# A change to a kernel

A Trainium2 kernel in Tile for eight cores. Each change is traced through the code before it is run; then its result is given, and at the end why.

## The reference

~~~python
import jax, jax.numpy as jnp
from jax import lax
import numpy as np
D_MODEL = 1024
BATCH = 1
SEQ = 1024
DEPTH = 2
CHUNK = 64
D_BRANCH = 768
N_BRANCH = 3
CONV_K = 31
GMLP_BLOCK = 128
GMLP_HEADS = 4
GMLP_HD = D_BRANCH // GMLP_HEADS
POOL_WINDOWS = (2, 4, 8, 16)
POOL_GROUPS = 4
POOL_GD = D_BRANCH // POOL_GROUPS
D_FF = 2 * D_MODEL
FFN_K = 3
EPS = 1e-6
OFF_CONV = 0
OFF_GMLP = 2 * D_BRANCH
OFF_POOL = 4 * D_BRANCH
OFF_GATE = 5 * D_BRANCH
N_IN = 5 * D_BRANCH + N_BRANCH * D_MODEL
kernel_name = "hybrid_conv_gmlp_pool_encoder"
def rmsnorm(x, g):
    xf = x.astype(jnp.float32)
    y = xf * lax.rsqrt(jnp.mean(xf * xf, axis=-1, keepdims=True) + EPS)
    return (y * g.astype(jnp.float32)).astype(x.dtype)
def layernorm(x, g, b):
    xf = x.astype(jnp.float32)
    mu = jnp.mean(xf, axis=-1, keepdims=True)
    var = jnp.mean(jnp.square(xf - mu), axis=-1, keepdims=True)
    y = (xf - mu) * lax.rsqrt(var + EPS)
    return (y * g.astype(jnp.float32) + b.astype(jnp.float32)).astype(x.dtype)
def dwconv_causal(x, w):
    k, c = w.shape
    filt = w.astype(x.dtype)[:, None, :]
    return lax.conv_general_dilated(
        x, filt, window_strides=(1,), padding=[(k - 1, 0)],
        dimension_numbers=("NWC", "WIO", "NWC"), feature_group_count=c)
def multiscale_pool(p, pool_w, pool_scale):
    b, s, _ = p.shape
    pf = p.astype(jnp.float32)
    c = jnp.cumsum(pf, axis=1)
    pos = (jnp.arange(s) + 1)[None, :, None]
    outs = []
    for g, w in enumerate(POOL_WINDOWS):
        cg = c[..., g * POOL_GD:(g + 1) * POOL_GD]
        prev = jnp.pad(cg[:, :-w], ((0, 0), (w, 0), (0, 0)))
        cnt = jnp.minimum(pos, w).astype(jnp.float32)
        outs.append((cg - prev) / cnt)
    pooled = (jnp.concatenate(outs, axis=-1) - pf).astype(p.dtype)
    pooled = pooled.reshape(b, s, POOL_GROUPS, POOL_GD)
    mixed = jnp.einsum("bsgc,gcd->bsgd", pooled, pool_w).reshape(b, s, D_BRANCH)
    return mixed * pool_scale
def hybrid_mixer(xn, w_in, b_in, conv_w, conv_ln_g, conv_ln_b, conv_proj,
                 gmlp_ln_g, gmlp_ln_b, gmlp_ws, gmlp_bs, gmlp_proj,
                 pool_w, pool_scale, pool_proj, w_out):
    b, s, _ = xn.shape
    z = xn @ w_in + b_in
    zc = z[..., OFF_CONV:OFF_GMLP]
    zg = z[..., OFF_GMLP:OFF_POOL]
    zp = z[..., OFF_POOL:OFF_GATE]
    zgate = z[..., OFF_GATE:]
    a = zc[..., :D_BRANCH] * jax.nn.sigmoid(zc[..., D_BRANCH:])
    a = dwconv_causal(a, conv_w)
    a = jax.nn.silu(layernorm(a, conv_ln_g, conv_ln_b))
    h_a = a @ conv_proj
    zg = jax.nn.gelu(zg)
    u, v = zg[..., :D_BRANCH], zg[..., D_BRANCH:]
    v = layernorm(v, gmlp_ln_g, gmlp_ln_b)
    v = v.reshape(b, s // GMLP_BLOCK, GMLP_BLOCK, GMLP_HEADS, GMLP_HD)
    blk = jnp.arange(GMLP_BLOCK) // CHUNK
    mask = (blk[None, :] <= blk[:, None]).astype(gmlp_ws.dtype)
    ws = gmlp_ws * mask[None]
    sv = jnp.einsum("hij,bnjhd->bnihd", ws, v) + gmlp_bs.T[:, :, None]
    h_b = (u * sv.reshape(b, s, D_BRANCH)) @ gmlp_proj
    h_c = multiscale_pool(zp, pool_w, pool_scale) @ pool_proj
    gates = jax.nn.sigmoid(zgate).reshape(b, s, N_BRANCH, D_MODEL)
    y = gates[..., 0, :] * h_a + gates[..., 1, :] * h_b + gates[..., 2, :] * h_c
    return y @ w_out
def conv_ffn(xn, w_up, ffn_conv_w, w_down):
    h = xn @ w_up
    h = dwconv_causal(h, ffn_conv_w)
    g, val = h[..., :D_FF], h[..., D_FF:]
    return (jax.nn.gelu(g) * val) @ w_down
def setup_float32(seed: int = 0) -> dict:
    key = jax.random.key(0)
    ks = iter(jax.random.split(key, 32))
    f32 = jnp.float32
    def nrm(shape, scale):
        return jax.random.normal(next(ks), shape, f32) * scale
    L = DEPTH
    return {
        "x": nrm((BATCH, SEQ, D_MODEL), 1.0),
        "attn_norm_g": 1.0 + nrm((L, D_MODEL), 0.02),
        "w_in": nrm((L, D_MODEL, N_IN), D_MODEL ** -0.5),
        "b_in": nrm((L, N_IN), 0.02),
        "conv_w": nrm((L, CONV_K, D_BRANCH), CONV_K ** -0.5),
        "conv_ln_g": 1.0 + nrm((L, D_BRANCH), 0.02),
        "conv_ln_b": nrm((L, D_BRANCH), 0.02),
        "conv_proj": nrm((L, D_BRANCH, D_MODEL), D_BRANCH ** -0.5),
        "gmlp_ln_g": 1.0 + nrm((L, D_BRANCH), 0.02),
        "gmlp_ln_b": nrm((L, D_BRANCH), 0.02),
        "gmlp_ws": nrm((L, GMLP_HEADS, GMLP_BLOCK, GMLP_BLOCK), GMLP_BLOCK ** -0.5),
        "gmlp_bs": 1.0 + nrm((L, GMLP_HEADS, GMLP_BLOCK), 0.02),
        "gmlp_proj": nrm((L, D_BRANCH, D_MODEL), D_BRANCH ** -0.5),
        "pool_w": nrm((L, POOL_GROUPS, POOL_GD, POOL_GD), POOL_GD ** -0.5),
        "pool_scale": 1.0 + nrm((L, D_BRANCH), 0.02),
        "pool_proj": nrm((L, D_BRANCH, D_MODEL), D_BRANCH ** -0.5),
        "w_out": nrm((L, D_MODEL, D_MODEL), D_MODEL ** -0.5),
        "ffn_norm_g": 1.0 + nrm((L, D_MODEL), 0.02),
        "w_up": nrm((L, D_MODEL, 2 * D_FF), D_MODEL ** -0.5),
        "ffn_conv_w": nrm((L, FFN_K, 2 * D_FF), FFN_K ** -0.5),
        "w_down": nrm((L, D_FF, D_MODEL), D_FF ** -0.5),
        "final_norm_g": 1.0 + nrm((D_MODEL,), 0.02),
    }
def reference_float32(x, attn_norm_g, w_in, b_in, conv_w, conv_ln_g, conv_ln_b, conv_proj,
              gmlp_ln_g, gmlp_ln_b, gmlp_ws, gmlp_bs, gmlp_proj,
              pool_w, pool_scale, pool_proj, w_out,
              ffn_norm_g, w_up, ffn_conv_w, w_down, final_norm_g):
    for l in range(DEPTH):
        h = rmsnorm(x, attn_norm_g[l])
        x = x + hybrid_mixer(h, w_in[l], b_in[l], conv_w[l], conv_ln_g[l], conv_ln_b[l],
                             conv_proj[l], gmlp_ln_g[l], gmlp_ln_b[l], gmlp_ws[l],
                             gmlp_bs[l], gmlp_proj[l], pool_w[l], pool_scale[l],
                             pool_proj[l], w_out[l])
        h = rmsnorm(x, ffn_norm_g[l])
        x = x + conv_ffn(h, w_up[l], ffn_conv_w[l], w_down[l])
    return rmsnorm(x, final_norm_g)
_first_inputs = setup_float32
def setup_float32(seed=0):
    import zlib
    import numpy as np
    out = dict(_first_inputs(seed))
    spreads = {}
    factors = {'b_in': 3.157,
     'conv_ln_g': 5.856,
     'conv_ln_b': 6.999,
     'gmlp_ln_g': 7.906,
     'gmlp_ln_b': 7.164,
     'gmlp_bs': 6.712,
     'pool_scale': 4.881,
     'ffn_norm_g': 3.073,
     'final_norm_g': 2.744}
    for name, (base, spread) in spreads.items():
        noise = np.random.default_rng([zlib.crc32(name.encode()), seed]).standard_normal(out[name].shape)
        drawn = base * np.exp(spread * noise) if base else spread * noise
        out[name] = __import__('jax').numpy.asarray(drawn.astype(out[name].dtype))
    for name, factor in factors.items():
        out[name] = (out[name] * factor).astype(out[name].dtype)
    return out
_narrow_inputs = setup_float32
def setup_float32(seed=0):
    out = dict(_narrow_inputs(seed))
    wider = {'conv_ln_g': 3.79,
     'conv_ln_b': 3.22,
     'gmlp_ln_g': 3.8,
     'gmlp_ln_b': 3.75,
     'gmlp_bs': 3.8,
     'pool_scale': 3.78,
     'final_norm_g': 3.08}
    for name, times in wider.items():
        mean = out[name].mean()
        out[name] = (mean + times * (out[name] - mean)).astype(out[name].dtype)
    return out
_drawn_inputs = setup_float32
def setup_float32(seed=0):
    import zlib
    import numpy as np
    out = dict(_drawn_inputs(seed))
    spreads = {}
    factors = {}
    for name, (base, spread) in spreads.items():
        noise = np.random.default_rng([zlib.crc32(name.encode()), seed]).standard_normal(out[name].shape)
        drawn = base * np.exp(spread * noise) if base else spread * noise
        out[name] = __import__('jax').numpy.asarray(drawn.astype(out[name].dtype))
    for name, factor in factors.items():
        out[name] = (out[name] * factor).astype(out[name].dtype)
    return out
def setup_inputs():
    return {k: jnp.asarray(v).astype(jnp.bfloat16) for k, v in setup_float32(0).items()}
def reference(**inputs):
    out = reference_float32(**{k: v.astype(jnp.float32) for k, v in inputs.items()})
    return jax.tree.map(lambda v: v.astype(jnp.bfloat16), out)
~~~

## The kernel

This version passes the check below. Parts that the changes do not touch are left out, as marked.

~~~python
import numpy as np
from concourse import bass, mybir
from concourse.libnrt import (
    PhysicalAddress,
    get_dma_mask_from_physical,
    logical_to_physical_core_id,
)
BF = mybir.dt.bfloat16
F32 = mybir.dt.float32
ALU = mybir.AluOpType
AF = mybir.ActivationFunctionType
ENG = mybir.EngineType
D = 1024
DB = 768
HB = 384
NT = 256
HALO = 32
# ... lines 18 to 23 left out
def _tables():
# ... lines 25 to 28 left out
    for r in range(8):
        q, hf = r // 2, r % 2
# ... lines 31 to 43 left out
def kernel(tc, ins, outs):
    nc = tc.nc
    out = outs[0]
    PE, V, A, G, SP = nc.tensor, nc.vector, nc.scalar, nc.gpsimd, nc.sync
# ... lines 48 to 51 left out
    with ExitStack() as es:
        cst = es.enter_context(tc.sbuf_pool(name="cst", bufs=1))
# ... lines 54 to 56 left out
        tmp = es.enter_context(tc.sbuf_pool(name="tmp", bufs=2))
# ... lines 58 to 62 left out
        fa = act.tile([128, 8, NT], BF, name="fa")
        xt = [fa[:].rearrange("p a b -> p (a b)")[:, i * D : (i + 1) * D] for i in range(2)]
        prg0 = act.tile([8, 128], BF, name="prg0")
        A.dma_start(out=prg0[:], in_=ins["attn_norm_g"][0].rearrange("(t p) -> t p", p=128))
        for i in range(2):
            (A if i else SP).dma_start(out=xt[i], in_=x[0, i * 128 : (i + 1) * 128, :])
        vp = [act.tile([128, 512], BF, name=f"vp{n}") for n in range(2)]
        V.memset(vp[0][:], 0.0)
        pid = nc.partition_id()
        hf = pid % 2
        op = 1 - hf
        xr = [act.tile([128, 4, NX], BF, name=f"xr{i}") for i in range(2)]
# ... lines 75 to 90 stand in the diff
        shared = [relb] + xr[:2] + hro[::2] + hrp[::2] + a2h + pbh + [dg] + vsr + csr + acr[:1] + gpr[:1] + yr[:1] + far[:1] + [fsr]
        cc = es.enter_context(
            tc.collective(
                replica_groups=[list(range(8))],
                shared_outs=[t[:] for t in shared],
# ... lines 96 to 98 left out
        es.enter_context(
            tc.manual_schedule(
                engines={ENG.PE, ENG.DVE, ENG.Activation, ENG.Pool, ENG.SP}
# ... lines 102 to 109 left out
        class Done:
# ... lines 111 to 113 left out
            def add(self, src, inc):
                if self.sem is None:
# ... lines 116 to 121 left out
            def flush(self):
                if self.sem is not None:
                    cc.wait_inc(self.sem, self.total, acquire_for_writing=self.srcs, block_collective=True)
                    self.sem = None
        def send(grp, dn):
# ... lines 127 to 133 left out
            for arm in tc.SwitchCoreId([ENG.Pool], n=256):
# ... lines 135 to 137 left out
                for (dst, src, tgt, eight), lsem in zip(grp, ls):
                    ph = logical_to_physical_core_id(base + tgt(r), arm.node_id_4, trn_type="TRN2")
# ... lines 140 to 146 left out
                    cc.remote_dma(dst, src, remote_sem=s, local_sem=lsem, pid=pa.pnc, routing_id=pa.rid, dma_engine_mask=mask)
            cc.wait_inc(s, sum(8 if e else 16 for *_, e in grp), acquire=[d for d, *_ in grp])
        dn_m, dn_y, dn_x, dn_f = Done(), Done(), Done(), Done()
        def send1(dst, src, dn, eight=False):
            send([(dst, src, peer, eight)], dn)
        def mm(ps, lhsT, rhs, start, stop):
            return PE.matmul(ps, lhsT=lhsT, rhs=rhs, start=start, stop=stop, skip_group_check=True)
        def pm():
            return pmm.tile([128, 512], F32, name="mm")
        def sm():
            return psm.tile([128, 512], F32, name="sm")
        def tf(n):
            return tfp.tile([128, NT], F32, name="tf")[:, 0:n]
        def tw():
            return twp.tile([128, 2, NX], F32, name="tw")
        flat = lambda t: t[:].rearrange("p a b -> p (a b)")
# ... lines 163 to 170 stand in the diff
        u = act.tile([128, 3, NT], BF, name="u")
        tg = act.tile([128, 12, NT], BF, name="tg")
# ... lines 173 to 186 stand in the diff
            def __init__(self):
                self.q = []
            def dma_start(self, **kw):
                self.q.append(kw)
            def go(self, n):
# ... lines 192 to 195 left out
        def params_g(l, eng):
            P = {}
            an = ins["attn_norm_g"][l]
            if l == 0:
                t = prg0
            else:
                t = act.tile([8, 128], BF, name=f"prg{l}")
                for o, hh in enumerate((hf, op)):
                    eng.dma_start(out=t[4 * o : 4 + 4 * o, :], in_=an[bass.ds(hh * 512, 512)].rearrange("(t p) -> t p", p=128))
            P["prg"] = t
            return P
        def params_g_fin(l):
            P = PRM[l]
            tpb = psm.tile([128, 1024], BF, name="sm")
            PE.transpose(tpb[:, 0:8], P["prg"][:], idb[0:8, 0:8])
            P["pg"] = act.tile([128, 8], F32, name=f"pg{l}")
            V.tensor_copy(out=P["pg"][:], in_=tpb[:, 0:8])
        def params_a(l, e1, e2, P):
            rows = prowa
# ... lines 215 to 222 stand in the diff
        def params_b(l, eng, P):
            bl = b_in[l]
            P["lngb"] = act.tile([128, 2, HB], BF, name=f"lngb{l}")
            eng.dma_start(out=bpt[:], in_=bl[bass.ds(4 * DB + hf * HB, HB)].partition_broadcast(128))
            eng.dma_start(out=bvt[:], in_=bl[bass.ds(3 * DB + hf * HB, HB)].partition_broadcast(128))
            rows = act.tile([128, 128], BF, name=f"prowb{l}")
            for j, key in enumerate(("conv_ln_g", "conv_ln_b")):
                for o, hh in enumerate((hf, op)):
                    eng.dma_start(out=rows[6 * j + 3 * o : 3 + 6 * j + 3 * o, :], in_=ins[key][l][bass.ds(hh * HB, HB)].rearrange("(t p) -> t p", p=128))
            eng.dma_start(out=rows[12:15, :], in_=ins["pool_scale"][l][bass.ds(hf * HB, HB)].rearrange("(t p) -> t p", p=128))
            for o, hh in enumerate((hf, op)):
                eng.dma_start(out=rows[15 + 4 * o : 19 + 4 * o, :], in_=ins["ffn_norm_g"][l][bass.ds(hh * 512, 512)].rearrange("(t p) -> t p", p=128))
            fw = ins["ffn_conv_w"][l].rearrange("a (s h c) -> (a s) h c", s=2, h=2)
            eng.dma_start(out=rows[23:71, :], in_=fw[:, bass.ds(hf, 1), :].rearrange("n h (t p) -> n (h t) p", p=128))
            for j, key in enumerate(("gmlp_ln_g", "gmlp_ln_b")):
                eng.dma_start(out=P["lngb"][:, j, :], in_=ins[key][l][bass.ds(hf * HB, HB)].partition_broadcast(128))
            P["bs"] = bst[l]
            eng.dma_start(out=P["bs"][:].rearrange("p h j -> p (h j)"), in_=ins["gmlp_bs"][l][bass.ds(hf * 2, 2), :].rearrange("h j -> (h j)").partition_broadcast(128))
            ws = act.tile([128, 2, 128], BF, name=f"ws{l}")
            eng.dma_start(out=ws[:], in_=ins["gmlp_ws"][l][bass.ds(hf * 2, 2), :, :].rearrange("h i j -> i h j"))
            P["wpm"] = wpt[l]
            pw = ins["pool_w"][l]
            eng.dma_start(out=P["wpm"][:, 0, 0:192], in_=pw[bass.ds(hf * 2, 1), 0:128, :].rearrange("g c d -> (g c) d"))
            eng.dma_start(out=P["wpm"][0:64, 1, 0:192], in_=pw[bass.ds(hf * 2, 1), 128:192, :].rearrange("g c d -> (g c) d"))
            eng.dma_start(out=P["wpm"][64:128, 1, 192:384], in_=pw[bass.ds(hf * 2 + 1, 1), 0:64, :].rearrange("g c d -> (g c) d"))
            eng.dma_start(out=P["wpm"][:, 2, 192:384], in_=pw[bass.ds(hf * 2 + 1, 1), 64:192, :].rearrange("g c d -> (g c) d"))
            P["raw"] = (rows, ws)
        def params_a_fin(l):
# ... lines 251 to 264 stand in the diff
            rows, ws = P["raw"]
            tpb = psm.tile([128, 1024], BF, name="sm")
            PE.transpose(tpb[:, 0:71], rows[0:71, :], idb[0:71, 0:71])
            for h in range(2):
                PE.transpose(tpb[:, 256 + 128 * h : 384 + 128 * h], ws[:, h, :], idb[:])
            pb = act.tile([128, 71], F32, name=f"ptb{l}")
            V.tensor_copy(out=pb[:], in_=tpb[:, 0:71])
            pbh = act.tile([128, 12], F32, name=f"ptbh{l}")
            V.tensor_scalar(out=pbh[:], in0=tpb[:, 0:12], scalar1=0.5, scalar2=None, op0=ALU.mult)
            wsT = act.tile([128, 2, 128], BF, name=f"wsT{l}")
            V.tensor_copy(out=wsT[:].rearrange("p a b -> p (a b)"), in_=tpb[:, 256:512])
            V.memset(wsT[64:128, :, 0:64], 0.0)
            P["pb"], P["pbh"], P["wsT"] = pb, pbh, wsT
        junk = flat(tg)
        idb = cst.tile([128, 128], BF, name="idb")
        G.memset(idb[:], 1.0)
# ... lines 281 to 287 stand in the diff
        wpt = [act.tile([128, 3, HB], BF, name=f"wpm{l}") for l in range(2)]
        for l in range(2):
            G.memset(wpt[l][:], 0.0)
        mask_ap = mask[:]
        pool_m = lambda n, g: tab[:, (n * 2 + g) * 144 : (n * 2 + g) * 144 + 128]
# ... lines 293 to 295 left out
        def half_load(t, src, c0, cols, kt, nat):
            hk = kt // 2
            if nat:
                if nat == 4:
                    hk //= 2
                for o in range(kt // hk):
                    SP.dma_start(out=t[:, o * hk : (o + 1) * hk, :], in_=src[o * hk * 128 : (o + 1) * hk * 128, bass.ds(c0, cols)].rearrange("(k p) c -> p k c", p=128))
                return
            for o, hh in enumerate((hf, op)):
# ... lines 305 to 308 left out
        def load_a(l, key, src, c0, kt, cols, nat=False):
# ... lines 310 to 313 left out
                        G.tensor_copy(out=t[:, kk, 0:1], in_=ones[:, 0:1]) if pace == "G" else A.copy(t[:, kk, 0:1], ones[:, 0:1])
# ... lines 315 to 317 left out
        def load_b(l, key, src, c0, nat=False, rows=None):
# ... lines 319 to 322 left out
                        G.tensor_copy(out=t[:, kk, 0:1], in_=ones[:, 0:1]) if pace == "G" else A.copy(t[:, kk, 0:1], ones[:, 0:1])
# ... lines 324 to 333 left out
        for l in range(2):
# ... lines 335 to 341 left out
            for n in range(6):
                load_b(l, ("g", n), wi, 5 * DB + (n // 2) * D + hf * 512 + (n % 2) * 256, nat)
            load_a(l, "pb", ins["gmlp_proj"][l], hf * 512, 6, 512)
            load_a(l, "pc", ins["pool_proj"][l], hf * 512, 6, 512)
            load_a(l, "pa", ins["conv_proj"][l], hf * 512, 6, 512)
            for n in range(2):
                load_b(l, ("wo", n), ins["w_out"][l], hf * 512 + n * 256)
            for a in range(4):
                for sec in range(2):
                    load_b(l, ("up", a, sec), ins["w_up"][l], sec * 2048 + hf * 1024 + a * 256)
            for o, hh in enumerate((hf, op)):
                for n in range(2):
                    load_b(l, ("dn", o, n), ins["w_down"][l], hf * 512 + n * 256, rows=hh * 1024)
        ia, ib = iter(QA), iter(QB)
        def nxt(it, n=1, pace=False):
            for _ in range(n):
                f = next(it, None)
# ... lines 359 to 370 stand in the diff
        params_a(0, SP, SP, PRM[0])
        SP.dma_start(out=tab[:], in_=tab_d[bass.ds(pid * 128, 128), :])
        nxt(ia, 2)
        xo = flat(sq)[:, 0:1024].rearrange("p (a b) -> p a b", a=2)
        for i in range(2):
            SP.dma_start(out=xo[:, i, :], in_=x[0, i * 128 : (i + 1) * 128, bass.ds(hf * 512, 512)])
        nxt(ia, 1)
        ones = cst.tile([128, 128], BF, name="ones")
        V.memset(ones[:], 1.0)
        mhalf = cst.tile([128, 4], F32, name="mhalf")
        V.memset(mhalf[:], -0.5)
        warm = cst.tile([128, 1], BF, name="warm")
        A.activation(warm[:], ones[:, 0:1], AF.Gelu_apprx_tanh)
        wps_ = pm()
        for _ in range(13):
            mm(wps_[:, 0:NT], vp[0][:, 0:128], vp[0][:, 0:NT], True, True)
        params_b(0, dq, PRM[0])
# ... lines 388 to 392 left out
        def bcast_col(ps, c0, vec, n, lo=0):
            dgt = dgp.tile([128, 128], BF, name="dgt")
            V.tensor_scalar(out=dgt[:], in0=idb[:], scalar1=vec, scalar2=None, op0=ALU.mult)
            mm(ps[:, c0 : c0 + n], ones[:], dgt[:, lo : lo + n], True, True)
        def rstd_bcast(r3, nh):
            bp = sm()
# ... lines 399 to 442 left out
        def split_stage(n, own, rest, nh, gn, xi, bpos, between=None):
# ... lines 444 to 451 left out
            else:
                diag(PRM[1], V, 2, (0, 1))
            st = sm()
            stat_mms(st, range(8), False, True)
            if nh:
                stat_mms(st, range(8), True, False)
            r3 = rstd_cols(st, 3 if nh else 2)
            for i in range(n):
                rest(i)
                if i == bpos:
                    rstd_bcast(r3, nh)
# ... lines 463 to 477 stand in the diff
        params_g_fin(0)
        for k0 in range(0, 8, 4):
            tps = []
            for k in range(k0, k0 + 4):
                tp = pmm.tile([128, 1024], BF, name="mm")
                for i in range(2):
                    PE.transpose(tp[:, i * 128 : (i + 1) * 128], xt[i][:, k * 128 : (k + 1) * 128], idb[:])
                tps.append(tp)
            for k in range(k0, k0 + 4):
                g = PRM[0]["pg"][:, k : k + 1]
                if k % 2:
                    A.mul(xg[:, k, 2:NX], tps[k - k0][:, 0:NT], g)
                else:
# ... lines 491 to 496 stand in the diff
        r3 = rstd_cols(ss, 2)
        G.tensor_copy(out=mask[:], in_=tab[:, 576:577])
        G.memset(ptok[:], 0.0)
# ... lines 500 to 505 stand in the diff
            order = [("z2", 0), ("z2", 1), ("z2", 2), ("z1", 0), ("z1", 1), ("z1", 2), ("p", 0), ("p", 1), ("u", 0), ("u", 1), ("u", 2)]
            places = [(0, 0), (1, 0), (2, 0), (0, 1), (1, 1), (2, 1), (3, 0), (4, 0), (5, 0), (5, 1), (6, 0)]
            def z_mm(i, k):
                nm, t = order[i]
                b, o = places[i]
                if nm == "p":
                    mm(banks[b][:, 0:HB], xg[:, k, 2 + t * 128 : 130 + t * 128], W["p"][:, k, :], k == 0, k == 7)
                else:
                    mm(banks[b][:, o * NT : (o + 1) * NT], W[nm][:, k, t * 128 : (t + 1) * 128], xg[:, k, 2:NX], k == 0 and o == 0, k == 7)
# ... lines 515 to 526 left out
            else:
                def z_between():
                    nxt(ia, 1, True)
                    nxt(ib, 4, True)
                    for g in (4, 5):
                        diag(P, G, g)
# ... lines 533 to 537 left out
            rbw = rb[:, 2:NX].unsqueeze(1).to_broadcast([128, 2, NT])
            def bank_evac(b):
                e = tw()[:, :, 0:NT]
                V.tensor_tensor(out=e, in0=banks[b][:].rearrange("p (a b) -> p a b", a=2), in1=rbw, op=ALU.mult)
                return e
            def z_act(t, e):
                th, z1 = tf(NT), tf(NT)
# ... lines 545 to 557 stand in the diff
            def u_act(t, src):
                A.activation(u[:, t, :], src, AF.Gelu_apprx_tanh, bias=pta[:, 6 + t : 7 + t])
            def make_h():
                for k in range(8):
                    V.tensor_tensor(out=h[:, k, 2:NX], in0=xg[:, k, 2:NX], in1=rb[:, 2:NX], op=ALU.mult)
            z0 = z_act(0, bank_evac(0))
            z1 = z_act(1, bank_evac(1))
            if l:
# ... lines 566 to 569 left out
                z_fin(0, z0)
                z_fin(1, z1)
                z_fin(2, z2)
            else:
                z_fin(0, z0)
# ... lines 575 to 580 stand in the diff
            e3 = bank_evac(5)
            u_act(0, e3[:, 0, :])
            u_act(1, e3[:, 1, :])
            e4 = tf(NT)
            V.tensor_tensor(out=e4, in0=banks[6][:, 0:NT], in1=rb[:, 2:NX], op=ALU.mult)
            u_act(2, e4)
# ... lines 587 to 598 stand in the diff
                params_a(1, dq, dq, PRM[1])
                params_b(1, dq, PRM[1])
                dq.go(4)
            vst = tmp.tile([128, 4], F32, name="vst")
            for n in range(2):
                ps = pm()
                for k in range(8):
                    mm(ps[:, 0:HB], xg[:, k, 2 + n * 128 : 2 + (n + 1) * 128], W["v"][:, k, :], k == 0, k == 7)
                V.scalar_tensor_tensor(out=vg[n][:], in0=ps[:, 0:HB], scalar=r3[:, n : n + 1], in1=bvt[:], op0=ALU.mult, op1=ALU.add)
                A.activation(vg[n][:], vg[n][:], AF.Gelu_apprx_tanh, accum_out=vst[:, 2 * n : 2 * n + 1])
                A.activation(flat(csq)[:, n * HB : (n + 1) * HB], vg[n][:], AF.Square, accum_out=vst[:, 2 * n + 1 : 2 * n + 2])
# ... lines 610 to 612 left out
            dq.go(4)
            if l == 0:
                diag(PRM[0], G, 2)
                diag(PRM[0], V, 3)
                diag(PRM[0], V, 4)
# ... lines 618 to 624 stand in the diff
                    nxt(ib, 1)
                    dq.go(5)
                    if i == 1:
# ... lines 628 to 634 stand in the diff
                for k in range(8):
                    mm(ps[:, 0:NT], W["g", n][:, k, t * 128 : (t + 1) * 128], h[:, k, 2:NX], k == 0, k == 7)
                if l == 0 and i in (1, 3, 5):
                    nxt(ib)
                A.activation(tg[:, i, :], ps[:, 0:NT], AF.Tanh, bias=ptah[:, 15 + i : 16 + i], scale=0.5)
            for i in range(6):
                gate(i)
                if l == 0 and i < 4:
                    tp = pmm.tile([128, 1024], BF, name="mm")
                    for o in range(2):
                        PE.transpose(tp[:, o * 128 : (o + 1) * 128], xo[:, o, i * 128 : (i + 1) * 128], idb[:])
                    A.copy(xres[:, i, :], tp[:, 0:NT])
            if l == 0:
                params_b_fin(0)
            ptb, pth = P["pb"], P["pbh"]
            vt = tmp.tile([128, 2, 2], F32, name="vt")
            V.tensor_tensor(out=vt[:].rearrange("p a b -> p (a b)"), in0=vst[:], in1=vsr[l][:], op=ALU.add)
            vrs = tmp.tile([128, 2, 2], F32, name="vrs")
            ln_small(vrs, vt, DB, (lambda: diag(PRM[0], V, 5)) if l == 0 else None)
            for n in range(2):
                vh = tmp.tile([128, HB], BF, name="vh")
                V.tensor_scalar(out=vh[:], in0=vg[n][:], scalar1=vrs[:, n, 0:1], scalar2=vrs[:, n, 1:2], op0=ALU.mult, op1=ALU.add)
                V.tensor_tensor(out=vh[:], in0=vh[:], in1=P["lngb"][:, 0, :], op=ALU.mult)
                V.tensor_tensor(out=vp[n][:, 0:192], in0=vh[:, 0:192], in1=P["lngb"][:, 1, 0:192], op=ALU.add)
                V.tensor_tensor(out=vp[n][:, 320:512], in0=vh[:, 192:384], in1=P["lngb"][:, 1, 192:384], op=ALU.add)
            seg = {0: [(slice(0, 128), 0)], 1: [(slice(128, 256), 0), (slice(256, 384), 1)], 2: [(slice(384, 512), 1)]}
            for t in range(3):
                ps = pm()
                for n in range(2):
                    before = ptok[:, 0, :] if n else pbh[l][:]
                    for i, (c, g) in enumerate(seg[t]):
                        mm(ps[:, n * 128 : (n + 1) * 128], ptok[:, n, c], pool_m(n, g), i == 0, False)
                    for i, (c, g) in enumerate(seg[t]):
                        mm(ps[:, n * 128 : n * 128 + 16], before[:, c], pool_p(n, g), False, i == len(seg[t]) - 1)
# ... lines 669 to 683 stand in the diff
            gate(6)
            if l:
# ... lines 686 to 698 stand in the diff
            wsT = P["wsT"]
            for t in range(3):
                ps = pm()
                for n in range(2):
                    o = ps[:, n * 128 : (n + 1) * 128]
                    if t == 0:
                        parts = [(vp[n][:, 0:128], 0)]
                    elif t == 1:
                        parts = [(vp[n][:, 128:256], 0), (vp[n][:, 256:384], 1)]
                    else:
                        parts = [(vp[n][:, 384:512], 1)]
                    for i, (lt, hd) in enumerate(parts):
                        mm(o, lt, wsT[:, hd, :], i == 0, i == len(parts) - 1)
                gb = tf(NT)
                for p, hd in {0: ((slice(0, 128), 0),), 1: ((slice(0, 64), 0), (slice(64, 128), 1)), 2: ((slice(0, 128), 1),)}[t]:
                    np_ = p.stop - p.start
                    V.tensor_tensor(out=gb[p, :].rearrange("p (n j) -> p n j", n=2), in0=ps[p, 0:NT].rearrange("p (n j) -> p n j", n=2), in1=P["bs"][p, hd, :].unsqueeze(1).to_broadcast([np_, 2, 128]), op=ALU.add)
# ... lines 716 to 725 stand in the diff
                for k in ks:
                    mm(ps[:, 0:NT], P["wpm"][:, k, t * 128 : (t + 1) * 128], pl[:, k, :], k == ks[0], k == ks[-1])
                A.mul(gps[:, 3 + t, :], ps[:, 0:NT], ptb[:, 12 + t : 13 + t])
            send1(gpr[l][:, 3:6, :], gps[:, 3:6, :], dn_m)
            if l:
                rel = cc.sems[sem_i[0]]
                sem_i[0] += 1
                lsem = dn_m.add(rels[:], 7 * 8)
                for arm in tc.SwitchCoreId([ENG.Pool], n=256):
                    r = arm.logical % 8
                    me = int(arm) % 128
                    for d in range(1, 8):
                        ph = logical_to_physical_core_id(arm.logical - r + (r + d) % 8, arm.node_id_4, trn_type="TRN2")
                        pa = PhysicalAddress.from_phys(ph)
                        mask = get_dma_mask_from_physical(me, ph) & EIGHT
# ... lines 741 to 744 left out
            else:
                params_a_fin(1)
                diag(PRM[1], G, 0)
                diag(PRM[1], G, 1, (0, 1))
            for i in range(9, 11):
                gate(i)
                if l and i == 9:
# ... lines 752 to 773 stand in the diff
            gate(11)
            if l == 0:
                params_g_fin(1)
            def proj(nm, mo, own, pr):
                ps = pm()
                for k in range(6):
                    rhs = own[:, k, :] if k < 3 else pr[:, k - 3, :]
                    mm(ps[:, 0:NT], W[nm][:, k, mo * 128 : (mo + 1) * 128], rhs, k == 0, k == 5)
                return ps
            for mo in range(4):
                ps = proj("pb", mo, gps[:, 0:3, :], gpr[l][:, 0:3, :])
                V.scalar_tensor_tensor(out=ycb[:, mo, :], in0=tg[:, 4 + mo, :], scalar=1.0, in1=ps[:, 0:NT], op0=ALU.add, op1=ALU.mult)
            for mo in range(4):
                ps = proj("pc", mo, gps[:, 3:6, :], gpr[l][:, 3:6, :])
                yt = tf(NT)
                V.scalar_tensor_tensor(out=yt, in0=tg[:, 8 + mo, :], scalar=1.0, in1=ps[:, 0:NT], op0=ALU.add, op1=ALU.mult)
                G.tensor_tensor(out=ycb[:, mo, :], in0=ycb[:, mo, :], in1=yt, op=ALU.add)
            if l == 0:
                params_b_fin(1)
            for mo in range(4):
                ps = proj("pa", mo, acs[:], acr[l][:])
# ... lines 795 to 799 left out
            fn = ptb[:, 15:23]
# ... lines 801 to 846 left out
            src = {}
            for k in range(8):
                (V if k < 5 else G).tensor_tensor(out=h[:, k, 0:NF], in0=xg[:, k, 0:NF], in1=rb[:, 0:NF], op=ALU.mult)
            def up_mm(i):
                ps = pm()
# ... lines 852 to 918 left out
            else:
# ... lines 920 to 939 left out
                def fin_send(n):
                    lsem = dn_y.add(of[:, n, :], 32)
                    np_ = 4
                    pw = 128 // np_
                    parts = [slice(a * pw, a * pw + pw) for a in range(np_)]
                    pr = cc.sems[sem_i[0]]
                    sems = [cc.sems[sem_i[0] + 1 + a] for a in range(np_)]
                    sem_i[0] += 1 + np_
                    for arm in tc.SwitchCoreId([ENG.Pool], n=256):
                        r = arm.logical % 8
                        me = int(arm) % 128
                        if n == 0:
                            cc.wait_inc(rel, 7 * 8, acquire=[relb[:], dg[:]], block_collective=True)
                        ph = logical_to_physical_core_id(arm.logical - r, arm.node_id_4, trn_type="TRN2")
# ... lines 954 to 958 left out
                        for sem, p in zip(sems, parts):
                            cc.remote_dma(fin[p, r // 2, n, r % 2, 0:w], of[p, n, 0:w], remote_sem=pr if r < 2 else sem, local_sem=lsem, pid=pa.pnc, routing_id=pa.rid, dma_engine_mask=mask)
                        if r == 0:
                            cc.wait_inc(pr, 2 * np_ * 8, acquire=[fin[:, 0, n, :, :]])
                            for sem, p in zip(sems, parts):
# ... lines 964 to 1002 left out
~~~

## The check

Each version is built for the chip and then run in the instruction-level simulator with its race detector on. The run must end, and the outputs must be finite and agree with the reference within bounds. A version can fail by a data race, a semaphore race, a deadlock, NaN or inf, wrong values, a read of memory that it has not written, or a refusal by the build. The simulator fills memory that was never written with NaN and refuses most reads of bytes that still belong to an earlier tile. Tile gives a tile its slot at its first write; tiles of one tag take their slots in the order in which the code first writes them, while other ready work may be reordered; a deadlock over slots is found when the kernel is built.

## Change 1, to the kernel above

~~~diff
--- before.py
+++ after.py
@@ -75,16 +75,16 @@
         xr.append(xr[0])
         hro = [act.tile([128, 4, 2], BF, name=f"hro{i}") for i in range(3)]
         hrp = [act.tile([128, 4, 2], BF, name=f"hrp{i}") for i in range(3)]
-        a2h = [act.tile([128, 6, HALO // 2], BF, name=f"a2h{l}") for l in range(2)]
+        a2h = [act.tile([128, 12, HALO // 4], BF, name=f"a2h{l}") for l in range(2)]
         pbh = [act.tile([128, 512], BF, name=f"pbh{l}") for l in range(2)]
         vsr = [act.tile([128, 4], F32, name=f"vsr{l}") for l in range(2)]
-        csr = [act.tile([128, 4], F32, name=f"csr{l}") for l in range(2)]
+        csr = [act.tile([64, 8], F32, name=f"csr{l}") for l in range(2)]
         acr = [act.tile([128, 3, NT], BF, name="acr")] * 2
         gpr = [act.tile([128, 6, NT], BF, name="gpr")] * 2
         yr = [act.tile([128, 4, NT], BF, name="yr")] * 2
         far = [act.tile([128, 8, NT], BF, name="far")] * 2
         fsr = act.tile([128, 2], F32, name="fsr")
-        dg = act.tile([128, 6, 32, 64], BF, name="dg")
+        dg = act.tile([128, 12, 36, 32], BF, name="dg")
         fin = dg[:].rearrange("p a b c -> p (a b c)")[:, 0:8192].rearrange("p (a b c d) -> p a b c d", a=4, b=2, c=2)
         relb = act.tile([128, 8], BF, name="relb")
         rels = act.tile([128, 1], BF, name="rels")
@@ -163,8 +163,8 @@
         xres = act.tile([128, 4, NT], F32, name="xres")
         xs = act.tile([128, 4, NT], BF, name="xs")
         sq = act.tile([128, 8, NX], BF, name="sq")
-        a2 = act.tile([128, 6, 144], BF, name="a2")
-        cs = act.tile([128, 3, NT], BF, name="cs")
+        a2 = act.tile([128, 12, 72], BF, name="a2")
+        aph = act.tile([128, 3, 4, 64], BF, name="aph")
         csq = act.tile([128, 3, NT], BF, name="csq")
         acs = act.tile([128, 3, NT], BF, name="acs")
         gps = act.tile([128, 6, NT], BF, name="gps")
@@ -173,14 +173,16 @@
         ys = act.tile([128, 4, NT], BF, name="ys")
         ycb = act.tile([128, 4, NT], F32, name="ycb")
         rb = act.tile([128, NX], BF, name="rb")
-        lnb = act.tile([128, 2, NT], BF, name="lnb")
         xg = act.tile([128, 8, NX], BF, name="xg")
+        cs = flat(xg)[:, 0:768].rearrange("c (t p m) -> c t p m", t=3, p=4)
+        l8 = flat(xg)[0:64, 768:1280].rearrange("c (j p m) -> c j p m", j=2, p=4)
+        lnb = flat(xg)[:, 1280:1792].rearrange("c (j m) -> c j m", j=2)
         h = act.tile([128, 8, NX], BF, name="h")
         ptok = act.tile([128, 2, 512], BF, name="ptok")
         bvt = act.tile([128, HB], BF, name="bvt")
         bpt = act.tile([128, HB], BF, name="bpt")
         prowa = act.tile([27, 128], BF, name="prowa")
-        cwr = flat(ys)[0:32, 0:768].rearrange("j (g p c) -> j g p c", g=6, p=2)
+        cwrs = [flat(t)[0:34, 0:1536].rearrange("j (g p c) -> j g p c", g=12, p=4) for t in (gps, fa)]
         pl = act.tile([128, 3, NT], BF, name="pl")
         vg = [act.tile([128, HB], F32, name=f"vg{n}") for n in range(2)]
         class Later:
@@ -215,8 +217,8 @@
             bl = b_in[l]
             bz = bl[0 : 5 * DB].rearrange("(n h c) -> n h c", n=5, h=2)
             bg = bl[5 * DB : 5 * DB + 3 * D].rearrange("(n h c) -> n h c", n=3, h=2)
-            for pi in range(2):
-                e1.dma_start(out=cwr[1 - pi : 32 - pi, :, pi, :], in_=ins["conv_w"][l][:, bass.ds(hf * HB, HB)].rearrange("j (g c) -> j g c", g=6))
+            for pi in range(4):
+                e1.dma_start(out=cwrs[l][3 - pi : 34 - pi, :, pi, :], in_=ins["conv_w"][l][:, bass.ds(hf * HB, HB)].rearrange("j (g c) -> j g c", g=12))
             e2.dma_start(out=rows[0:15, :], in_=bz[:, bass.ds(hf, 1), :].rearrange("n h (t p) -> n (h t) p", p=128))
             e2.dma_start(out=rows[15:27, :], in_=bg[:, bass.ds(hf, 1), :].rearrange("n h (t p) -> n (h t) p", p=128))
             P["rowsA"] = rows
@@ -251,14 +253,14 @@
             P = PRM[l]
             tpb = psm.tile([128, 1024], BF, name="sm")
             PE.transpose(tpb[:, 0:27], P["rowsA"][:], idb[0:27, 0:27])
-            for g in range(6):
-                PE.transpose(tpb[:, 32 + g * 32 : 64 + g * 32], cwr[:, g, :, :].rearrange("j p c -> j (p c)"), idb[0:32, 0:32])
+            for g in range(12):
+                PE.transpose(tpb[:, 32 + g * 34 : 66 + g * 34], cwrs[l][:, g, :, :].rearrange("j p c -> j (p c)"), idb[0:34, 0:34])
             pa = act.tile([128, 27], F32, name=f"pta{l}")
             V.tensor_copy(out=pa[:], in_=tpb[:, 0:27])
             pah = act.tile([128, 27], F32, name=f"ptah{l}")
             V.tensor_scalar(out=pah[:], in0=tpb[:, 0:27], scalar1=0.5, scalar2=None, op0=ALU.mult)
-            cw = act.tile([128, 6, 32], BF, name=f"cw{l}")
-            V.tensor_scalar(out=cw[:].rearrange("p a b -> p (a b)"), in0=tpb[:, 32:224], scalar1=0.5, scalar2=None, op0=ALU.mult)
+            cw = act.tile([128, 12, 34], BF, name=f"cw{l}")
+            V.tensor_scalar(out=cw[:].rearrange("p a b -> p (a b)"), in0=tpb[:, 32:440], scalar1=0.5, scalar2=None, op0=ALU.mult)
             P["pa"], P["pah"], P["cw"] = pa, pah, cw
         def params_b_fin(l):
             P = PRM[l]
@@ -281,7 +283,8 @@
         G.affine_select(out=idb[:], in_=idb[:], compare_op=ALU.is_equal, fill=0.0, base=0, pattern=[[-1, 128]], channel_multiplier=1)
         PRM = [None, None]
         PRM[0] = params_g(0, A)
-        V.memset(cwr, 0.0)
+        V.memset(cwrs[0], 0.0)
+        V.memset(dg[:, :, 0:2, :], 0.0)
         tab = cst.tile([128, 578], BF, name="tab")
         mask = cst.tile([128, 1], F32, name="mask")
         bst = [act.tile([128, 2, 128], BF, name=f"bs{l}") for l in range(2)]
@@ -359,12 +362,13 @@
                 if f is not None:
                     f(pace)
         def diag(P, eng, g, parts=None):
-            for i0 in range(0, 32, 8):
-                if parts is None or i0 // 8 in parts:
+            for i in range(4):
+                if parts is None or i in parts:
+                    gi, i0 = 2 * g + i // 2, (i % 2) * 17
                     eng.tensor_tensor(
-                        out=dg[:, g, i0 : i0 + 8, :],
-                        in0=e64[:].unsqueeze(1).to_broadcast([128, 8, 64]),
-                        in1=P["cw"][:, g, i0 : i0 + 8].unsqueeze(2).to_broadcast([128, 8, 64]),
+                        out=dg[:, gi, 2 + i0 : 19 + i0, :],
+                        in0=e32[:].unsqueeze(1).to_broadcast([128, 17, 32]),
+                        in1=P["cw"][:, gi, i0 : i0 + 17].unsqueeze(2).to_broadcast([128, 17, 32]),
                         op=ALU.mult,
                     )
         nxt(ia, 2)
@@ -463,15 +467,15 @@
                     if between:
                         between()
             return r3
-        def ln_small(dst, tot, cnt, between=None):
-            mu = tmp.tile([128, 2], F32, name="mu")
+        def ln_small(dst, tot, cnt, between=None, np_=128, nn=2):
+            mu = tmp.tile([np_, nn], F32, name=f"mu{nn}")
             V.tensor_scalar(out=mu[:], in0=tot[:, :, 0], scalar1=1.0 / cnt, scalar2=None, op0=ALU.mult)
-            m2 = tmp.tile([128, 2], F32, name="m2")
+            m2 = tmp.tile([np_, nn], F32, name=f"m2{nn}")
             V.tensor_tensor(out=m2[:], in0=mu[:], in1=mu[:], op=ALU.mult)
-            vr = tmp.tile([128, 2], F32, name="vr")
+            vr = tmp.tile([np_, nn], F32, name=f"vr{nn}")
             V.scalar_tensor_tensor(out=vr[:], in0=tot[:, :, 1], scalar=1.0 / cnt, in1=m2[:], op0=ALU.mult, op1=ALU.subtract)
             V.tensor_scalar(out=vr[:], in0=vr[:], scalar1=0.0, scalar2=EPS, op0=ALU.max, op1=ALU.add)
-            G.tensor_tensor(out=dst[:, :, 0], in0=vr[:], in1=mhalf[:, 0:2], op=ALU.pow)
+            G.tensor_tensor(out=dst[:, :, 0], in0=vr[:], in1=mhalf[0:np_, 0:nn], op=ALU.pow)
             if between:
                 between()
             V.scalar_tensor_tensor(out=dst[:, :, 1], in0=mu[:], scalar=-1.0, in1=dst[:, :, 0], op0=ALU.mult, op1=ALU.mult)
@@ -491,6 +495,12 @@
                     V.tensor_scalar(out=xg[:, k, 2:NX], in0=tps[k - k0][:, 0:NT], scalar1=g, scalar2=None, op0=ALU.mult)
         e64 = cst.tile([128, 64], BF, name="e64")
         V.tensor_tensor(out=e64[:], in0=idb[:, 0:64], in1=idb[:, 64:128], op=ALU.add)
+        e32 = cst.tile([128, 32], BF, name="e32")
+        V.tensor_tensor(out=e32[:], in0=e64[:, 0:32], in1=e64[:, 32:64], op=ALU.add)
+        sel = cst.tile([128, 4], BF, name="sel")
+        G.memset(sel[:], 0.0)
+        for b in range(4):
+            G.memset(sel[32 * b : 32 * b + 32, 3 - b : 4 - b], 1.0)
         ss = cst.tile([128, 4], F32, name="ss0")
         A.activation(junk[:, 0:D], xt[0], AF.Square, accum_out=ss[:, 0:1])
         V.scalar_tensor_tensor(out=junk[:, D : 2 * D], in0=xt[1], scalar=1.0, in1=xt[1], op0=ALU.mult, op1=ALU.mult, accum_out=ss[:, 1:2])
@@ -500,6 +510,7 @@
         for l in range(2):
             G.memset(pbh[l][0:112, :], 0.0)
         G.memset(vp[1][:], 0.0)
+        G.memset(cwrs[1], 0.0)
         for l in range(2):
             P, W = PRM[l], WS[l]
             banks = [pm() for _ in range(7)]
@@ -545,13 +556,16 @@
                 A.activation(th, e[:, 0, :], AF.Tanh, bias=ptah[:, 3 + t : 4 + t], scale=0.5)
                 A.activation(z1, e[:, 1, :], AF.Identity, bias=pta[:, t : t + 1])
                 return th, z1
-            ph = lambda ap: ap.rearrange("c (s p) -> c p s", p=2)
+            ph = lambda ap: ap.rearrange("c (m p) -> c p m", p=4)
             def z_fin(t, z):
-                th, z1 = ph(z[0]), ph(z[1])
-                for pi in range(2):
-                    for j in range(2):
-                        sl = slice(64 * j, 64 * j + 64)
-                        V.scalar_tensor_tensor(out=a2[64 * pi : 64 * pi + 64, 2 * t + j, 16:144], in0=th[sl, pi, :], scalar=1.0, in1=z1[sl, pi, :], op0=ALU.add, op1=ALU.mult)
+                V.scalar_tensor_tensor(out=aph[:, t, :, :], in0=ph(z[0]), scalar=1.0, in1=ph(z[1]), op0=ALU.add, op1=ALU.mult)
+            def moves_in(fn, pis):
+                for pi in pis:
+                    for j in range(4):
+                        fn(
+                            a2[32 * pi : 32 * pi + 32, :, 8:72].rearrange("c (t j) m -> c t j m", j=4)[:, :, j, :],
+                            aph[32 * j : 32 * j + 32, :, pi, :],
+                        )
             def p_evac(n):
                 for c, o, w in ((0, 0, 192), (192, 320, 192)):
                     V.scalar_tensor_tensor(out=ptok[:, n, o : o + w], in0=banks[3 + n][:, c : c + w], scalar=r3[:, n : n + 1], in1=bpt[:, c : c + w], op0=ALU.mult, op1=ALU.add)
@@ -575,6 +589,7 @@
                 z2 = z_act(2, bank_evac(2))
                 z_fin(1, z1)
                 z_fin(2, z2)
+                moves_in(A.copy, range(4))
                 make_h()
                 p_evac(0)
                 p_evac(1)
@@ -587,12 +602,14 @@
             if l:
                 nxt(ia, 1, True)
                 nxt(ib, 1, True)
-            a2s = tmp.tile([128, 6, HALO // 2], BF, name="a2s")
-            G.tensor_copy(out=a2s[:], in_=a2[:, :, 128:144])
+                moves_in(A.copy, range(4))
+            if l == 0:
+                diag(PRM[0], G, 0)
+            a2s = tmp.tile([128, 12, HALO // 4], BF, name="a2s")
+            G.tensor_copy(out=a2s[:], in_=a2[:, :, 64:72])
             send([(a2h[l][:], a2s[:], nxt_same, True), (pbh[l][112:128, :], ptok[112:128, 1, :], nxt_same, True)], dn_m)
             if l == 0:
-                for g in (0, 1):
-                    diag(PRM[0], G, g)
+                diag(PRM[0], G, 1)
             if l == 0:
                 nxt(ia, 1)
                 PRM[1] = params_g(1, dq)
@@ -618,7 +635,7 @@
             else:
                 diag(P, V, 2, (2, 3))
                 diag(P, V, 3, (0, 1))
-                V.tensor_scalar(out=a2[:, :, 0:16], in0=a2h[l][:], scalar1=mask_ap, scalar2=None, op0=ALU.mult)
+                V.tensor_scalar(out=a2[:, :, 0:8], in0=a2h[l][:], scalar1=mask_ap, scalar2=None, op0=ALU.mult)
                 diag(P, V, 3, (2, 3))
             if l == 0:
                 for i in range(4):
@@ -628,7 +645,7 @@
                         nxt(ia, 1)
             dq.go(99)
             if l == 0:
-                V.tensor_scalar(out=a2[:, :, 0:16], in0=a2h[l][:], scalar1=mask_ap, scalar2=None, op0=ALU.mult)
+                V.tensor_scalar(out=a2[:, :, 0:8], in0=a2h[l][:], scalar1=mask_ap, scalar2=None, op0=ALU.mult)
             def gate(i):
                 n, t = i // 2, i % 2
                 ps = pm()
@@ -669,15 +686,12 @@
                 A.copy(pl[:, t, :], ps[:, 0:NT])
             for t in range(3):
                 ps = pm()
-                for j in range(2):
-                    for d in range(16):
-                        mm(ps[:, j * 128 : (j + 1) * 128], dg[:, 2 * t + j, 2 * d : 2 * d + 2, :].rearrange("p a b -> p (a b)"), a2[:, 2 * t + j, 1 + d : 129 + d], d == 0 and j == 0, d == 15)
-                ct_ = ph(cs[:, t, :])
-                for pp in range(2):
-                    for j in range(2):
-                        o, i_ = ct_[64 * j : 64 * j + 64, 1 - pp, :], ps[64 * pp : 64 * pp + 64, j * 128 : (j + 1) * 128]
-                        A.copy(o, i_)
-                A.activation(csq[:, t, :], cs[:, t, :], AF.Square)
+                for j in range(4):
+                    for d in range(9):
+                        mm(ps[:, j * 64 : (j + 1) * 64], dg[:, 4 * t + j, 4 * d : 4 * d + 4, :].rearrange("p a b -> p (a b)"), a2[:, 4 * t + j, d : 64 + d], d == 0 and j == 0, d == 8)
+                c4 = aph[:, t, :, :].rearrange("p a b -> p (a b)")
+                A.copy(c4, ps[:, 0:NT])
+                A.activation(csq[:, t, :], c4, AF.Square)
                 if l and t == 0:
                     nxt(ib, 1, True)
                     nxt(ia, 1, True)
@@ -686,13 +700,18 @@
                 V.memset(dg[:, 0, 0, 0:1], 0.0)
                 V.tensor_copy(out=rels[:], in_=dg[:, 0, 0, 0:1])
             st = sm()
-            for n in range(2):
-                for j, src in enumerate((cs, csq)):
-                    for t in range(3):
-                        mm(st[:, 2 * n + j : 2 * n + j + 1], src[:, t, n * 128 : (n + 1) * 128], ones[:, 0:1], t == 0, t == 2)
-            cst_t = tmp.tile([128, 4], F32, name="cst")
-            V.tensor_copy(out=cst_t[:], in_=st[:, 0:4])
+            for j, src in enumerate((aph[:].rearrange("p t a b -> p (t a b)"), flat(csq))):
+                for t in range(12):
+                    mm(st[0:64, 4 * j : 4 * j + 4], src[:, t * 64 : (t + 1) * 64], sel[:], t == 0, t == 11)
+            cst_t = tmp.tile([64, 8], F32, name="cst")
+            V.tensor_copy(out=cst_t[:], in_=st[0:64, 0:8])
             send1(csr[l][:], cst_t[:], dn_m)
+            def moves_out(fn, bs):
+                for b in bs:
+                    for j in range(4):
+                        fn(cs[32 * j : 32 * j + 32, :, 3 - b, :], aph[32 * b : 32 * b + 32, :, j, :])
+            moves_out(A.copy, (0, 1))
+            moves_out(lambda o, i: G.tensor_copy(out=o, in_=i), (2, 3))
             if l:
                 nxt(ia, 1, "G")
                 nxt(ib, 1, "G")
@@ -716,10 +735,10 @@
                 V.tensor_tensor(out=gps[:, t, :], in0=gb, in1=u[:, t, :], op=ALU.mult)
             send1(gpr[l][:, 0:3, :], gps[:, 0:3, :], dn_m)
             gate(7)
-            ct = tmp.tile([128, 2, 2], F32, name="ct")
+            ct = tmp.tile([64, 2, 4], F32, name="ct")
             V.tensor_tensor(out=ct[:].rearrange("p a b -> p (a b)"), in0=cst_t[:], in1=csr[l][:], op=ALU.add)
-            crs = tmp.tile([128, 2, 2], F32, name="crs")
-            ln_small(crs, ct, DB)
+            crs = tmp.tile([64, 4, 2], F32, name="crs")
+            ln_small(crs, ct[:].rearrange("p a b -> p b a"), DB, None, 64, 4)
             for t in range(3):
                 ps = pm()
                 ks = {0: (0, 1), 1: (0, 1, 2), 2: (1, 2)}[t]
@@ -752,22 +771,29 @@
                     nxt(ib, 1, True)
             bp = sm()
             for j in range(2):
-                for n in range(2):
-                    bcast_col(bp, j * NT + n * 128, crs[:, n, j : j + 1], 128)
-            V.tensor_copy(out=lnb[:].rearrange("p a b -> p (a b)"), in_=bp[:, 0:512])
+                V.tensor_tensor(
+                    out=l8[:, j, :, :],
+                    in0=idb[0:64, 0:64].unsqueeze(1).to_broadcast([64, 4, 64]),
+                    in1=crs[:, :, j].unsqueeze(2).to_broadcast([64, 4, 64]),
+                    op=ALU.mult,
+                )
+                mm(bp[:, j * NT : (j + 1) * NT], ones[0:64, :], l8[:, j, :, :].rearrange("p a b -> p (a b)"), True, True)
+            V.tensor_copy(out=lnb.rearrange("p a b -> p (a b)"), in_=bp[:, 0:512])
             t1s, t2s = [], []
             for t in range(3):
-                t1 = tmp.tile([128, NT], BF, name=f"t1{t}")
-                V.tensor_tensor(out=t1[:], in0=cs[:, t, :], in1=lnb[:, 0, :], op=ALU.mult)
-                V.tensor_tensor(out=t1[:], in0=t1[:], in1=lnb[:, 1, :], op=ALU.add)
+                t1 = flat(sq)[:, 1024 + t * NT : 1024 + (t + 1) * NT]
+                V.tensor_tensor(out=t1, in0=cs[:, t, :, :].rearrange("p a b -> p (a b)"), in1=lnb[:, 0, :], op=ALU.mult)
+                V.tensor_tensor(out=t1, in0=t1, in1=lnb[:, 1, :], op=ALU.add)
                 t2 = tf(NT)
-                A.activation(t2, t1[:], AF.Tanh, bias=pth[:, 6 + t : 7 + t], scale=pth[:, t : t + 1])
+                A.activation(t2, t1, AF.Tanh, bias=pth[:, 6 + t : 7 + t], scale=pth[:, t : t + 1])
                 t1s.append(t1)
                 t2s.append(t2)
             for t in range(3):
                 t1 = t1s[t]
-                V.tensor_scalar(out=t1[:], in0=t1[:], scalar1=pth[:, t : t + 1], scalar2=pth[:, 6 + t : 7 + t], op0=ALU.mult, op1=ALU.add)
-                V.scalar_tensor_tensor(out=acs[:, t, :], in0=t2s[t], scalar=1.0, in1=t1[:], op0=ALU.add, op1=ALU.mult)
+                V.tensor_scalar(out=t1, in0=t1, scalar1=pth[:, t : t + 1], scalar2=pth[:, 6 + t : 7 + t], op0=ALU.mult, op1=ALU.add)
+                pm4 = lambda ap: ap.rearrange("c (p m) -> c p m", p=4)
+                phv = lambda ap: ap.rearrange("c (m p) -> c p m", p=4)
+                V.scalar_tensor_tensor(out=phv(acs[:, t, :]), in0=pm4(t2s[t]), scalar=1.0, in1=pm4(t1), op0=ALU.add, op1=ALU.mult)
             send1(acr[l][:], acs[:], dn_m)
             if l:
                 nxt(ib, 2, "G")
~~~

### Trace

**Step 1, the hunks.**
- Tiles: `a2h` [128,12,8], `csr` [64,8], `dg` [128,12,36,32], with `fin` still its first 8192 elements.
- `a2` becomes [128,12,72]. `aph` is new. `cs`, `l8` and `lnb` are views of `xg`. `cwrs` are views of `gps` and `fa`.
- `params_a`: four shifted loads. `params_a_fin`: twelve 34-column transposes and `cw` [128,12,34].
- Memsets of `cwrs[0]`, `cwrs[1]` and `dg[:, :, 0:2, :]`. `diag` is re-indexed over `e32`.
- `ln_small` gains sizes and tags such as `mu4`. `e32` and `sel` are new.
- `z_fin` writes `aph`, and `moves_in` fills `a2`. Halo slices become 64:72 and 0:8, and one `diag` moves.
- Convolution: 4 groups × 9 matmuls. Statistics use `sel`, then `moves_out`.
- `ct`, `crs`, the `l8` broadcast, `t1` in `sq`, and `acs` written through a phase view.

**Step 2, tap arithmetic.** The loads `cwrs[l][3 - pi : 34 - pi, :, pi, :]` put tap k at row k+3-pi. `diag` puts row r at slot r+2. The matmul with index d reads slots 4d+a, so k = 4d+a-5+pi. The `a2` column d+m holds time 4(m+d-8)+pi. A causal tap k adds 30-k, so the output time is 4m+3-a, independent of d and pi.
Trips: d=0, a=0, pi=0 gives k=-5, slot 0, zero by the `dg` memset. d=4, a=1, pi=2 gives k=14. d=8, a=3, pi=3 gives k=33, row 33, zero by the `cwrs` memset.
Is any tap lost? At a=0, pi=0 the list is 3,7,…,27. At a=0, pi=3 it ends at 30. At a=3, pi=2 it begins at 0. All 31 taps appear once per output phase.

**Step 3, `dg` coverage.** Parts 0 and 1 write slots 2..18 and 19..35 of gi=2g, and parts 2 and 3 do the same for 2g+1. For g=5, gi reaches 11. The last `cw` slice is 17:34. Layer 0 prints g=0..5: G 0, G 1, G 2, V 3, V 4, and V 5 inside `ln_small`. Layer 1 keeps the old split by parts; the line for g=1 parts 2 and 3 is left out. Slots 0 and 1 stay zero until layer 1's `V.memset(dg[:, 0, 0, 0:1], 0.0)`, which follows the convolution.

**Step 4, transposes.** Starts 32+34g are even and counts are 34, so each bf16 pair is an aligned word, as the Trainium skill's PSUM page requires of 2-byte transposes. The 27-column one zeroes column 27, before column 32. The last ends at 32+11·34+34=440, matching `tpb[:, 32:440]`, 408=12·34. The tile is 2 KiB, one bank.

**Step 5, staging aliases.** `cwrs[0]` needs 1536 elements and `gps` has 6·256=1536. It is loaded by `params_a(0)`. Does a `gps` product land before its transposes? The layer-0 fin call is not printed, but `pta` is needed by `z_act`, well before the first `gps` write. `cwrs[1]` shares bytes with `xt` in `fa`. The xt transposes and both squares are traced before `G.memset(cwrs[1], 0.0)`, and the dependency is tracked. `params_a_fin(1)` is traced before the feed-forward part. Two extra queued loads are drained by the `dq.go` calls.

**Step 6, input moves.** `aph[32j+c, t, p, m]` holds channel 128t+32j+c at time 4m+p. `moves_in` sends it to `a2[32pi+c, 4t+j, 8+m]`; both sides are [32,3,64], with starts 0/32/64/96. Channel 32g+c with g=4t+j matches the weights. In layer 1 the call stands after `z_fin(2, z2)` and before `a2s`. Columns 64:72 are the last 32 times and land in 0:8, times -32..-1.

**Step 7, convolution PSUM.** Only j=0, d=0 has start. It clears the bank's bits over all four quadrants. For j=1..3, the d=0 matmul overwrites its clear 64 columns and the later ones add. Reads reach column 72 at d=8. The copy back to `aph` follows the moves that read it. It now holds `aph[32a+c, t, j, m]` at phase 3-a.

**Step 8, statistics.** `sel[32b.., 3-b]` is one, so `st[m, 4j+phase]` sums 12 chunks of 32 channels, 384 in all. The second group's start clears bits only; the first group is complete and keeps its data. `cst_t` reads [0:64, 0:8], all written. The send is [64,8] to [64,8]. Sixty-four partitions divide by 16, and the expected total of 16 is unchanged.
`ct` is [stat, phase], and the rearrange yields [64,4,2] with `tot[:, :, 0]` the sums. `mhalf` has four columns.

**Step 9, `xg` reuse.** Ranges 0:768, 768:1280 and 1280:1792 lie within 2064 and are disjoint. Who still needs `xg`? Projections z, p, u and v precede; the gates read `h`, so `make_h` precedes gate 0, although layer 1's call is not printed. The feed-forward `xg` is produced after `acr`, in lines left out; it depends on the new residual, and its halo columns must come from neighbours at that point. No printed reader wants old contents.

**Step 10, output moves and broadcast.** `moves_out` writes phases 3, 2 on ScalarE and 1, 0 on GpSimd, so all 12 blocks of `cs` are filled. The operands are SBUF only, so GpSimd meets no PSUM. It reads partitions 64..127 and writes all four quadrants. The read data come from ScalarE, so a wait exists. The Trainium skill does not say that such a partition shift is barred.
`l8[k,j,p,m]` is nonzero only at k=m and equals `crs[m,p,j]`. K=64 with ones gives `bp` in phase-major order, like `cs`. `idb` and `crs` both start at partition 0.

**Step 11, `t1` and `acs`.** `t1` occupies `sq` 1024:1792, above `xo` and inside 2064. Inputs are read as (p m) and written as (m p), so `acs` is in time order for the projection and for the peer.

**Step 12, release in layer 1.** Could peers write `fin` while the convolution matmuls read `dg`? The `rels` send is traced on Pool after the `gps` sends, whose data come from later matmuls, and TensorE completes matmuls in order.

**Step 13, space.** Added: `dg` 3072, `cw` 864, `e32` 64, `sel` 32, small tags 192, making 4224 bytes. Removed: `lnb` 1024 and `t1` 3072, making 4096; `aph` equals the old `cs`. Net growth is about 128 bytes, and the total cannot be formed.

**Step 14, weighing.** No fault is found. The riskiest new access is `cs`, `l8` and `lnb` over `xg`; `for k in range(8): V.tensor_tensor(out=h[:, k, 2:NX]…` closes it, because the gates no longer need `xg`. The remaining doubts are the unprinted `xg` refill and the 128 bytes. The version is expected to pass.

Verdict before the run: it passes the check (chance of passing: 83 in 100).

### Result

The version passed the check.

## Why change 1 passed

A near version gave wrong values:

~~~text
AssertionError: relative error 6.220188e-01 > 2e-2
assert 0.6220187980840762 < 0.02
~~~

From that version to this one:

~~~diff
--- before.py
+++ after.py
@@ -502,5 +502,4 @@
         for b in range(4):
             G.memset(sel[32 * b : 32 * b + 32, 3 - b : 4 - b], 1.0)
-        G.memset(cwrs[1], 0.0)
         ss = cst.tile([128, 4], F32, name="ss0")
         A.activation(junk[:, 0:D], xt[0], AF.Square, accum_out=ss[:, 0:1])
@@ -512,4 +511,5 @@
             G.memset(pbh[l][0:112, :], 0.0)
         G.memset(vp[1][:], 0.0)
+        G.memset(cwrs[1], 0.0)
         for l in range(2):
             P, W = PRM[l], WS[l]
~~~

The near version zeroes `cwrs[1]` before the sums of squares read the tile that it overlays. `cwrs[1]` is `flat(fa)[0:34, 0:1536]`, and `xt` is two views of 1024 elements of that same `fa`.

On partitions 0 to 33 the early `G.memset(cwrs[1], 0.0)` therefore wipes all of `xt[0]` and the first 512 elements of `xt[1]`. The xt transposes come earlier in the code, so `xg` is right. But `A.activation(junk[:, 0:D], xt[0], AF.Square, accum_out=ss[:, 0:1])` then sums zeros for tokens 0 to 33. The `xt[1]` sum misses half of its row for tokens 128 to 161. `rstd_cols(ss, 2)` turns these into scales that are too large, which gives a finite relative error of 0.622 against 2e-2.

The rule comes from the language's dependency tracking: overlapping accesses are ordered as the code writes them. Both orders are therefore free of races, and only one is right.

The passing version has the memset after `r3 = rstd_cols(ss, 2)` and `G.memset(vp[1][:], 0.0)`, behind both squares, and before the queued `params_a(1, dq, dq, PRM[1])` loads fill it. The size of the scales was not run separately.

The trace in hindsight. The forecast was right. Step 5 decided it: it places both squares before `G.memset(cwrs[1], 0.0)`, the very order that the near version breaks. Step 14 instead named the `xg` views as riskiest.

Step 13 is false in part: "`cw` 864" and "about 128 bytes". `cw` holds 408 elements, 816 bytes, padded to 832 against 384 before: 896 for both layers. With the padded sizes that the step uses for `sel` and the small tags, the sum is 4256 - 4096 = 160 bytes.

Steps 3, 5, 8 and 9 rested partly on left-out lines: one `diag` part, the layer-0 `params_a_fin` call, the remote count, and layer 1's `make_h` and the `xg` refill. The pass settles these doors and the space for the simulator; no chip was run.

To carry over. When a staging buffer is overlaid on a tile that held an input, list every reader of the old data, statistics passes as well as transposes. Check that the first write under the new name, a clearing memset included, stands after all of them in the code.
